# A change to a kernel

A Trainium2 kernel in raw Bass. Each change is traced through the code before it is run; then its result is given, and at the end why.

## The inputs

From the reference program:

~~~python
D_MODEL = 1024
BATCH = 1
SEQ = 1024
DEPTH = 2
DEC_BATCH = 8
DEC_SEQ = 8
PAST_LEN = 8192
PAGE_SIZE = 128
HEAD_DIM = 64
A_WIDTH = D_MODEL // 4
B_WIDTH = D_MODEL // 2
C_WIDTH = D_MODEL - A_WIDTH - B_WIDTH
A_HEADS = A_WIDTH // HEAD_DIM
B_HEADS = B_WIDTH // HEAD_DIM
B_KV_HEADS = B_HEADS // 2
C_HEADS = C_WIDTH // HEAD_DIM
MIX_WIDTH = A_WIDTH + B_WIDTH + C_WIDTH
IDX_HEADS = 8
IDX_DIM = 64
TOPK_MAX = 256
Q_BLOCK = 128
ROT_DIM = HEAD_DIM // 4
ROPE_THETA = 500000.0
MLSTM_CHUNK = 64
DECAY_LORA = 64
AAA_LORA = 64
GATE_LORA = 128
RWKV_LN_EPS = 64e-5
NORM_EPS = 1e-6
D_FF = ((8 * D_MODEL + 767) // 768) * 256
A_SPLITS = (A_WIDTH, A_WIDTH, A_WIDTH, A_WIDTH, 2 * A_HEADS)
B_SPLITS = (B_WIDTH, B_KV_HEADS * HEAD_DIM, B_KV_HEADS * HEAD_DIM,
            IDX_HEADS * IDX_DIM, IDX_DIM, IDX_HEADS)
C_SPLITS = (C_WIDTH, C_WIDTH, C_WIDTH, DECAY_LORA, AAA_LORA, GATE_LORA)
A_PROJ = sum(A_SPLITS)
B_PROJ = sum(B_SPLITS)
C_PROJ = sum(C_SPLITS)
~~~

The reference program's inputs, by name, type and shape:

~~~text
x_prompt: float32 [1, 1024, 1024]
x_sample: float32 [8, 8, 1024]
cache_k: float32 [2, 640, 128, 4, 64]
cache_v: float32 [2, 640, 128, 4, 64]
cache_idx_k: float32 [2, 640, 128, 64]
state_mlstm_C: float32 [2, 8, 4, 64, 64]
state_mlstm_n: float32 [2, 8, 4, 64]
state_mlstm_m: float32 [2, 8, 4]
state_rwkv_shift: float32 [2, 8, 1024]
state_rwkv_S: float32 [2, 8, 4, 64, 64]
page_table: int32 [8, 64]
norm_mix: float32 [2, 1024]
w_in: float32 [2, 1024, 3664]
mlstm_gate_b: float32 [2, 8]
mlstm_norm: float32 [2, 256]
rwkv_mu: float32 [2, 1024]
rwkv_w0: float32 [2, 256]
rwkv_w2: float32 [2, 64, 256]
rwkv_a0: float32 [2, 256]
rwkv_a2: float32 [2, 64, 256]
rwkv_g2: float32 [2, 128, 256]
rwkv_k_k: float32 [2, 256]
rwkv_k_a: float32 [2, 256]
rwkv_r_k: float32 [2, 4, 64]
rwkv_ln_w: float32 [2, 256]
rwkv_ln_b: float32 [2, 256]
w_out: float32 [2, 1024, 1024]
norm_ffn: float32 [2, 1024]
w_gate: float32 [2, 1024, 2816]
w_up: float32 [2, 1024, 2816]
w_down: float32 [2, 2816, 1024]
norm_final: float32 [1024]
~~~

## The kernel

This version passes the check below. Parts that the changes do not touch are left out, as marked.

~~~python
from contextlib import ExitStack
import math
import numpy as np
import concourse.bass as bass
from concourse import mybir
F32 = mybir.dt.float32
U32 = mybir.dt.uint32
I32 = mybir.dt.int32
ALU = mybir.AluOpType
ACT = mybir.ActivationFunctionType
AX = mybir.AxisListType.X
P = 128
# ... lines 13 to 16 left out
DB = 8
DT = 8
NS = DB * DT
# ... lines 20 to 31 left out
TOPK = 256
PAGE = 128
NPAGES = 64
PAST = NPAGES * PAGE
HALF = PAST // 2
# ... lines 37 to 53 left out
class Stage:
# ... lines 55 to 60 left out
    def sb(self, name, shape, dt=F32):
        return self.ctx.enter_context(self.nc.sbuf_tensor(name, shape, dt, allow_name_mangling=True))
    def ps(self, name, shape):
        return self.ctx.enter_context(self.nc.psum_tensor(name, shape, F32, allow_name_mangling=True))
    def sem(self, name):
        s = self.nc.alloc_semaphore(name=f"{name}_{self.nc.next_id()}")
        self.sems.append(s)
        return s
# ... lines 69 to 78 left out
    def __init__(self, eng, sem, base=0):
        self.eng, self.sem, self.base, self.n = eng, sem, base, 0
# ... lines 81 to 89 left out
def all_rows(ap, n=P):
    return ap.partition_broadcast(n)
# ... lines 92 to 105 left out
def stage_project(nc, l, io, sc, const):
    NCH = len(PROJ_CHUNKS)
    NPLAIN, NROT, NTURNED = 5, 2, 11
    with Stage(nc) as st:
# ... lines 110 to 123 left out
        pt = [st.ps(f"pt{i}", [P, 4, P]) for i in range(2)]
        g_loaded, sumsq, root, normed, xT_psum, xT_ready, chunk_done, chunk_out, chain_s, rotated, turned, turned_out, t_stored = (st.sem(n) for n in (
# ... lines 126 to 128 left out
        x_loaded, c_loaded, stored = ([st.sem(f"{n}{b}") for b in range(2)] for n in ("x_loaded", "cs_loaded", "stored"))
        with nc.Block() as block:
# ... lines 131 to 256 left out
            def _(pe):
                ident = const["ident"][:, :]
# ... lines 259 to 300 left out
        with nc.Block() as block:
            @block.sync
            def _(sp):
# ... lines 304 to 308 left out
                for name, k in (("k", "k"), ("v", "v"), ("idx_k", "ik")):
                    flat = "o b t h d -> (o b t) (h d)" if name != "idx_k" else "o b t d -> (o b t) d"
# ... lines 311 to 317 left out
def stage_mlstm(nc, l, io, sc, const):
    H1 = HD + 1
    CHAINED = 21
    def group(seqs, W, tiles, row0, tag):
        G, L = seqs, W // seqs
        with Stage(nc) as st:
# ... lines 324 to 339 left out
            r = st.sb("rows", [AH, 4, W])
# ... lines 341 to 345 left out
            qk = st.sb("qkT", [HD, 8, W])
# ... lines 347 to 364 left out
            pS = st.ps("p_scores", [P, 512])
# ... lines 366 to 369 left out
            ident = const["ident"]
            loaded = st.sem("loaded")
# ... lines 372 to 414 left out
            T = min(tiles, 4)
            def body(i):
                S_ = st.sem
# ... lines 418 to 421 left out
                kw_r, st_p, chain_s, ms_r, rt_r, og_e, y_r = S_("kw_ready"), S_("state_psum"), S_("dve_chain"), S_("ms"), S_("root"), S_("og_exp"), S_("y_ready")
# ... lines 423 to 432 left out
                with nc.Block() as block:
# ... lines 434 to 527 left out
                    def _(dve):
                        def tile(t, b_):
# ... lines 530 to 552 left out
                            for bb in range(G):
                                s = slice(bb * L, (bb + 1) * L)
                                dve.tensor_tensor_scan(b[:, s], const["ones"][0:AH, 0:L], fr[:, 3, s], 0.0, ALU.mult, ALU.add)
                                last = dve.tensor_tensor_scan(m[:, s], fr[:, 3, s], ir[:, s], mp[:, bb:bb + 1], ALU.add, ALU.max)
# ... lines 557 to 625 left out
            stored = st.sem("stored")
# ... lines 627 to 656 left out
def stage_rwkv(nc, l, io, sc, const):
    CHAINED = 30
    def group(seqs, W, tiles, row0, tag):
# ... lines 660 to 665 left out
        with Stage(nc) as st:
# ... lines 667 to 695 left out
            X = st.sb("X", [P, CH, W])
# ... lines 697 to 709 left out
            ident = const["ident"]
# ... lines 711 to 717 left out
            loaded = st.sem("loaded")
            zeroed = st.sem("zeroed")
# ... lines 720 to 757 left out
            T = min(tiles, 4)
            def body(i):
                S_ = st.sem
# ... lines 761 to 765 left out
                var_r, std_r, y_r, chain_s, msk_r = (S_(n) for n in ("var", "std", "y_ready", "dve_chain", "masked"))
# ... lines 767 to 1038 left out
            stored = st.sem("stored")
# ... lines 1040 to 1061 left out
def stage_prompt_dsa(nc, l, io, sc, const):
    STRUCK = -3e38
    ROUNDS = TOPK // 8
    with Stage(nc) as st:
# ... lines 1066 to 1072 left out
        acc = st.sb("score", [P, SEQ])
# ... lines 1074 to 1080 left out
        ps = [st.ps(f"ps{b}", [P, 2, 512]) for b in range(2)]
        pt = st.ps("pt", [P, 2, 4, P])
        po = [st.ps(f"po{b}", [P, 512]) for b in range(2)]
        ident = const["ident"]
        k_loaded, ik_loaded, v_loaded, idx_p, idx_r, idx_used, s_p, s_r, mx_r, p_r, pt_p, pt_r, o_p, o_r, chain_s = (st.sem(n) for n in (
            "k_loaded", "ik_loaded", "v_loaded", "idx_psum", "idx_relu", "idx_added", "s_psum", "s_ready", "max_ready", "p_ready", "pT_psum", "pT_ready", "o_psum", "o_ready", "dve_chain"))
        q_loaded, stored = ([st.sem(f"{n}{b}") for b in range(2)] for n in ("q_loaded", "stored"))
        def seen(i):
            N = (i + 1) * P
            return N, [(c, min(512, N - c)) for c in range(0, N, 512)]
        def flat(bank):
            return bank[:, :, :].rearrange("p a n -> p (a n)")
        with nc.Block() as block:
# ... lines 1094 to 1113 left out
            def _(pe):
# ... lines 1115 to 1127 left out
                def score(i, h):
# ... lines 1129 to 1164 left out
            def _(act):
                def relus(i):
                    N = seen(i)[0]
# ... lines 1168 to 1174 left out
                for i in range(NT):
                    N = seen(i)[0]
                    if i + 1 < NT:
                        relus(i + 1)
                    for h in range(BH):
# ... lines 1180 to 1183 left out
                        act.activation(pr[h % 2][:, 0:N], s[h % 2][:, 0:N], ACT.Exp, bias=mx[:, 1, h:h + 1], scale=HD ** -0.5,
                                       accum_out=mx[:, 2, h:h + 1]).then_inc(p_r, 1)
# ... lines 1186 to 1190 left out
            def _(dve):
# ... lines 1192 to 1208 left out
                def strike(i, n):
                    N = seen(i)[0]
# ... lines 1211 to 1213 left out
                def make_bias(i):
                    N = seen(i)[0]
# ... lines 1216 to 1220 left out
                def mask_and_max(i, h):
                    H, N = BH * i + h, seen(i)[0]
# ... lines 1223 to 1252 left out
OFFS = 16
# ... lines 1254 to 1257 left out
def stage_sample_index(nc, l, io, sc, const):
    table = io["cache_idx_k"].rearrange("l n (c o) d -> (l n c) (o d)", o=OFFS)
    RING = 8
# ... lines 1261 to 1263 left out
    with Stage(nc) as st:
# ... lines 1265 to 1275 left out
        rows = [st.sb(f"row{b}", [DT, 2, HALF]) for b in range(2)]
        pt = [st.ps(f"pt{b}", [P, 4, P]) for b in range(2)]
# ... lines 1278 to 1280 left out
        pf = st.sb("pages_f", [P, 2 * DB])
        ident = const["ident"]
        chain_s = st.sem("dve_chain")
        loaded = st.sem("loaded")
# ... lines 1285 to 1308 left out
                chain(dve.tensor_scalar(pf[:, :], pf[:, :], float(RUNS), const["lbase"][:, 0:1], ALU.mult, ALU.add))
                for j in range(2):
                    dve.tensor_scalar(const["runs"][:, :, j], pf[:, :], const["sub"][:, j:j + 1], None, ALU.add)
                chain(dve.tensor_scalar(const["lbase"][:, :], const["lbase"][:, :], float(io["cache_k"].shape[1] * RUNS), None, ALU.add))
        st.close_sems()
        with nc.Fori(0, DB - U + 1, U) as b:
            (idx_r, q_r, kt_p, kt_r, i_p, i_r, w_p, w_r) = (st.sem(n) for n in (
                "idx_ready", "q_ready", "kT_psum", "kT_ready", "idx_psum", "relu_ready", "sum_psum", "sum_ready"))
            got = [st.sem(f"got{n}") for n in range(RING)]
            stored = [st.sem(f"stored{n}") for n in range(2)]
            with nc.Block() as block:
                @block.gpsimd
                def _(pool):
                    pool.wait_ge(idx_r, 1)
                    for g in range(4 * U):
                        if g >= RING:
                            pool.wait_ge(kt_p, 2 * (g - RING) + 2)
                        pool.indirect_dma_start(ring[g % RING][:, :], None, table,
                                                bass.IndirectOffsetOnAxis(ap=idx[:, g // 4, g % 4:g % 4 + 1], axis=0)).then_inc(got[g % RING], 16)
                @block.sync
                def _(sp):
                    for u in range(U):
                        sp.wait_ge(w_r, STEPS * (u + 1))
                        for f in range(2):
                            sp.dma_start(sc["score"][bass.ds((b + u) * DT + f * NS, DT), :], rows[u % 2][:, f, :]).then_inc(stored[u % 2], 16)
                        sp.dma_start(sc["score_new"][bass.ds((b + u) * DT, DT), :], rown[u % 2][:, :]).then_inc(stored[u % 2], 16)
# ... lines 1335 to 1337 left out
                def _(pe):
                    def turn(M):
                        g = M // 2
                        if M % 2 == 0:
                            pe.wait_ge(got[g % RING], 16 * (g // RING + 1))
                        if M >= 2:
                            pe.wait_ge(kt_r, M - 1)
# ... lines 1345 to 1347 left out
                        ins.then_inc(kt_p, 1)
                    def score(u, s):
# ... lines 1350 to 1352 left out
                        if s == 0:
                            pe.wait_ge(q_r, u + 1)
                            ins = pe.matmul(pi[J % 2][0:HD, 0:NS], iq[u % 2][0:HD, 0, :, :].rearrange("p h t -> p (h t)"), ikn[:, :], start=True, stop=True)
                        else:
                            pe.wait_ge(kt_r, M + 1)
# ... lines 1358 to 1395 left out
                def _(dve):
                    def copy_kt(M):
                        dve.wait_ge(kt_p, M + 1)
# ... lines 1399 to 1401 left out
                        dve.tensor_copy(kt[M % 2][:, :, :], pt[M % 2][:, :, :]).then_inc(kt_r, 1)
# ... lines 1403 to 1415 left out
                    def lay_queries(u):
# ... lines 1417 to 1423 left out
                        dve.tensor_copy(pk[u % 2][:, :, :].rearrange("p a t -> p (a t)"), pka[:, bass.ds(b + u, 1), :].rearrange("p o t -> p (o t)")).then_inc(q_r, 1)
# ... lines 1425 to 1441 left out
def stage_sample_select(nc, l, io, sc, const):
    BITS = 31
    N = HALF + NS
    with Stage(nc) as st:
        s = st.sb("s", [P, N])
        hit = st.sb("hit", [P, N])
        eq = st.sb("eq", [P, N])
        ones = st.sb("ones_row", [P, HALF])
        bit = st.sb("bit", [P, BITS], I32)
        bit_f = st.sb("bit_value", [P, BITS])
        thr = st.sb("thr", [P, 1], I32)
        cand = st.sb("cand", [P, 1], I32)
        keep = st.sb("keep", [P, 1], I32)
        zero = st.sb("zero", [P, 1])
# ... lines 1456 to 1462 stand in the diff
            "loaded", "filled", "counted", "total", "final_counted", "final_total", "ranked", "rank_total", "ends_ready", "table_ready", "stored", "dve_chain"))
        pair, below = const["masks"][:, HALVES, :], const["masks"][:, SECOND_HALF, :]
        new_bias = const["new_bias"]
        with nc.Block() as block:
            @block.sync
            def _(sp):
                for q in range(4):
                    sp.dma_start(s[:, q * 1024:(q + 1) * 1024], sc["score"][:, q * 1024:(q + 1) * 1024]).then_inc(loaded, 16)
                sp.dma_start(bit[:, :], io["bits"]).then_inc(loaded, 16)
                sp.dma_start(bit_f[:, :], io["bit_values"]).then_inc(loaded, 16)
# ... lines 1473 to 1480 stand in the diff
                sp.wait_ge(stored, 64)
            @block.tensor
            def _(pe):
                for k in range(BITS + 1):
# ... lines 1485 to 1490 left out
                pe.matmul(pfin[:, 3:4], below, s[:, HALF - 1:HALF], start=True, stop=True)
                pe.matmul(pfin[:, 4:5], pair, s[:, HALF - 1:HALF], start=True, stop=True).then_inc(rank_p, 1)
            @block.vector
            def _(dve):
                chain = Chain(dve, chain_s)
                def count(k, value):
                    dve.tensor_scalar(hit[:, :], s[:, :], value, 0.0, ALU.is_ge, ALU.add, accum_out=cnt[:, k:k + 1]).then_inc(counted, 1)
# ... lines 1498 to 1503 stand in the diff
                count(0, zero[:, 0:1])
                chain(dve.tensor_scalar(thr[:, :], ptot[:, 0:1], TOPK - 0.5, -1.0, ALU.is_lt, ALU.mult))
                for k in range(BITS):
                    chain(dve.tensor_tensor(cand[:, :], thr[:, :], bit[:, k:k + 1], ALU.bitwise_xor))
                    count(k + 1, cand[:, :].bitcast(F32))
                    chain(dve.scalar_tensor_tensor(out=keep[:, :], in0=ptot[:, k + 1:k + 2], scalar=TOPK - 0.5, in1=bit_f[:, k:k + 1], op0=ALU.is_ge, op1=ALU.mult))
# ... lines 1510 to 1512 left out
                dve.tensor_scalar(eq[:, 0:HALF], s[:, 0:HALF], t, 0.0, ALU.is_equal, ALU.add, accum_out=fin[:, 1:2]).then_inc(fin_c, 1)
# ... lines 1514 to 1520 left out
                rank = s
                chain(dve.tensor_tensor_scan(rank[:, 0:HALF], ones[:, :], eq[:, 0:HALF], 0.0, ALU.mult, ALU.add))
                chain(dve.scalar_tensor_tensor(out=eq[:, 0:HALF], in0=rank[:, 0:HALF], scalar=lim[:, 1:2], in1=eq[:, 0:HALF], op0=ALU.is_le, op1=ALU.mult))
                chain(dve.tensor_tensor(eq[:, 0:HALF], eq[:, 0:HALF], hit[:, 0:HALF], ALU.add))
                dve.tensor_tensor_scan(rank[:, 0:HALF], ones[:, :], eq[:, 0:HALF], 0.0, ALU.mult, ALU.add).then_inc(ranked, 1)
                dve.wait_ge(ranked, 1)
                chain(dve.tensor_tensor_scan(rank[0:NS, n], ones[0:NS, 0:NS], eq[0:NS, n], 0.0, ALU.mult, ALU.add))
                chain(dve.scalar_tensor_tensor(out=eq[0:NS, n], in0=rank[0:NS, n], scalar=lim[0:NS, 2:3], in1=eq[0:NS, n], op0=ALU.is_le, op1=ALU.mult))
                chain(dve.tensor_tensor(eq[0:NS, n], eq[0:NS, n], hit[0:NS, n], ALU.add))
                dve.tensor_scalar(new_bias[:, 0:NS], eq[0:NS, n], -1.0, -NEG, ALU.add, ALU.mult)
# ... lines 1531 to 1541 stand in the diff
    KW = KVH * HD
# ... lines 1543 to 1570 stand in the diff
        kn = st.sb("k_new", [P, 2, NS])
        vn = st.sb("v_new", [NS, KW])
        qd = st.sb("q_diag", [P, 2, GQ * STEP])
        qf = st.sb("q_rows", [P, 2, R])
        pd = st.sb("p_diag", [P, 2, GQ * STEP])
        pn = st.sb("p_new", [NS, R])
        kt = [st.sb(f"kT{b}", [P, 2, TOPK]) for b in range(2)]
        bias = st.sb("bias", [P, NKEY])
        held = st.sb("held", [P, 1])
        S = [st.sb(f"S{b}", [P, NKEY]) for b in range(2)]
        mx = [st.sb(f"mx{b}", [P, 4]) for b in range(2)]
        om = st.sb("o_masked", [R, KVH, HD])
        osum = st.sb("o_sum", [R, HD])
        o = [st.sb(f"o{b}", [R, HD]) for b in range(2)]
        pt = [st.ps(f"pt{b}", [P, 2, TOPK]) for b in range(2)]
        pS = [st.ps(f"pS{b}", [P, 512]) for b in range(2)]
# ... lines 1587 to 1597 stand in the diff
        n_q = lambda t, q: t[:, :, q * R:(q + 1) * R]
        diag = lambda t: t[:, :, :].rearrange("p a (q x) -> p a q x", x=STEP)
# ... lines 1600 to 1607 stand in the diff
                for g in range(QGROUPS):
                    sp.wait_ge(y_r, g + 1)
                    for q in range(GQ):
                        row = SEQ + g * GQ + q
                        sp.dma_start(sc["y"][row:row + 1, AW:AW + BW].rearrange("o (h d) -> (o h) d", d=HD), o[g % 2][q * BH:(q + 1) * BH, :]).then_inc(stored[g % 2], 16)
                for b in range(2):
# ... lines 1614 to 1647 stand in the diff
                    if n >= 2:
                        pe.wait_ge(kt_r, n - 1)
                    for f in range(2):
                        for a in range(2):
                            ins = pe.transpose(pt[n % 2][:, a, f * P:(f + 1) * P], kb[q][:, f, a * P:(a + 1) * P], ident[:, :])
                    ins.then_inc(kt_p, 1)
                def score(g, q):
                    n = g * GQ + q
                    pe.wait_ge(kt_r, n + 1)
                    for a in range(2):
                        ins = pe.matmul(pS[g % 2][:, 0:TOPK], n_q(qd, q)[:, a, :], kt[n % 2][:, a, :], start=(q == 0 and a == 0), stop=(q == GQ - 1 and a == 1))
                    ins.then_inc(qk, 1)
                def scores(g):
                    pe.wait_ge(q_r, g + 1)
                    if g:
                        pe.wait_ge(mx_r, g)
                    pe.matmul(pb[:, 0:NS + 1], masks[0:NS, ROWS_OF + g, :], const["new_bias"][:, :], start=True, stop=True).then_inc(bias_p, 1)
# ... lines 1665 to 1671 left out
                def values(g):
                    pe.wait_ge(e_r, g + 1)
                    if g:
                        pe.wait_ge(pd_r, g)
                    for f in range(2):
                        pe.transpose(pP[:, f, :], S[g % 2][:, f * P:(f + 1) * P], ident[:, :])
                    pe.transpose(pP[0:NS, 2, :], S[g % 2][:, TOPK:NKEY], ident[:, :]).then_inc(pT_p, 1)
                    pe.wait_ge(pd_r, g + 1)
                    if g:
                        pe.wait_ge(y_r, g)
                    out = pO[:, :, :].rearrange("r k d -> r (k d)")
                    for q in range(GQ):
                        pe.wait_ge(got_v[q], 32 * (g + 1))
                        for f in range(2):
# ... lines 1686 to 1691 stand in the diff
                    if g:
                        values(g - 1)
                values(QGROUPS - 1)
            @block.scalar
            def _(act):
                def turn_in(g, q):
                    n = g * GQ + q
                    act.wait_ge(kt_p, n + 1)
                    if n >= 2:
                        act.wait_ge(qk, n - 1)
                    act.activation(kt[n % 2][:, :, :], pt[n % 2][:, :, :], ACT.Copy).then_inc(kt_r, 1)
                def exps(g):
                    act.wait_ge(mx_r, g + 1)
                    act.activation(S[g % 2][:, :], S[g % 2][:, :], ACT.Exp, bias=mx[g % 2][:, 1:2], scale=HD ** -0.5, accum_out=mx[g % 2][:, 2:3]).then_inc(e_r, 1)
                for g in range(QGROUPS):
                    for q in range(GQ):
                        turn_in(g, q)
                        if g and q == 0:
                            exps(g - 1)
                exps(QGROUPS - 1)
# ... lines 1712 to 1753 stand in the diff
                    for e in range(2):
                        r = slice(HD * e, HD * e + HD)
                        for a in range(2):
                            src = qs[r, 2 * a:2 * a + 2, g * GQ:(g + 1) * GQ].rearrange("p j q -> p q j")
                            c = 4 * a + 2 * e
                            dve.tensor_copy(diag(qd)[r, a, :, c:c + 2], src)
                            ins = dve.tensor_copy(qf[r, a, :].rearrange("p (q h) -> p q h", h=BH)[:, :, c:c + 2], src)
                    ins.then_inc(q_r, 1)
                def mask_slots(g):
                    dve.wait_ge(bias_p, g + 1)
# ... lines 1764 to 1766 left out
                def mask_and_max(g):
                    dve.wait_ge(qk, (g + 1) * GQ)
                    if g >= 2:
                        dve.wait_ge(pT_p, g - 1)
                    chain(dve.tensor_tensor_reduce(S[g % 2][:, :], pS[g % 2][:, 0:NKEY], bias[:, :], 1.0, STRUCK_OUT, ALU.add, ALU.max, mx[g % 2][:, 0:1]))
                    dve.tensor_scalar(mx[g % 2][:, 1:2], mx[g % 2][:, 0:1], -HD ** -0.5, None, ALU.mult).then_inc(mx_r, 1)
                def place_probs(g):
                    dve.wait_ge(pT_p, g + 1)
                    if g:
                        dve.wait_ge(o_p, g)
                    dve.tensor_copy(diag(pd)[:, :, :, 0:BH], pP[:, 0:2, :].rearrange("p f (q h) -> p f q h", h=BH))
                    dve.tensor_copy(pn[:, :], pP[0:NS, 2, :]).then_inc(pd_r, 1)
                def finish(g):
                    b = g % 2
                    chain(dve.reciprocal(mx[b][:, 3:4], mx[b][:, 2:3]))
                    dve.wait_ge(o_p, g + 1)
                    chain(dve.tensor_tensor(om[:, :, :], pO[:, :, :], masks[:, KV_OF, 0:KVH].unsqueeze(2).to_broadcast([R, KVH, HD]), ALU.mult))
                    chain(dve.tensor_reduce(osum[:, :], om[:, :, :].rearrange("p k d -> p d k"), AX, ALU.add))
# ... lines 1785 to 1807 stand in the diff
                place_probs(QGROUPS - 1)
                finish(QGROUPS - 1)
def stage_mix_out(nc, l, io, sc, const, nT):
    with Stage(nc) as st:
# ... lines 1812 to 1820 left out
        pt = [st.ps(f"pt{i}", [P, 4, P]) for i in range(4)]
        w_loaded, g_loaded, yT_psum, yT_ready, mixed, x_new, sumsq, root, chain_s, normed, nT_psum, nT_ready = (st.sem(n) for n in (
            "w_loaded", "g_loaded", "yT_psum", "yT_ready", "mixed", "x_new", "sumsq", "root", "dve_chain", "normed", "nT_psum", "nT_ready"))
        y_loaded, x_loaded, stored = ([st.sem(f"{n}{b}") for b in range(2)] for n in ("y_loaded", "x_loaded", "stored"))
        with nc.Block() as block:
            @block.sync
            def _(sp):
# ... lines 1828 to 1843 left out
                sp.dma_start(g[:, :], all_rows(layer(io["norm_ffn"], l)[0, :])).then_inc(g_loaded, 16)
# ... lines 1845 to 1853 left out
            def _(pe):
                ident = const["ident"][:, :]
# ... lines 1856 to 1884 left out
            def _(act):
                def turn_in(t, b, first=False):
# ... lines 1887 to 1889 left out
                    act.activation(yT[b][:, 4:8, :], pt[1][:, :, :], ACT.Copy).then_inc(yT_ready, 1)
                def norm(t, b):
                    act.wait_ge(x_new, 2 * t)
                    act.activation(sq[:, :], x[b][:, :], ACT.Square, accum_out=stat[:, 0:1]).then_inc(sumsq, 1)
# ... lines 1894 to 1896 left out
                    act.activation(nT[:, 4:8, bass.ds((t - 1) * P, P)], pt[3][:, :, :], ACT.Copy).then_inc(nT_ready, 1)
# ... lines 1898 to 1905 left out
            def _(dve):
                def turn_in(t, b, first=False):
# ... lines 1908 to 1910 left out
                    dve.tensor_copy(yT[b][:, 0:4, :], pt[0][:, :, :]).then_inc(yT_ready, 1)
# ... lines 1912 to 1918 left out
                def turn_out(t):
                    dve.wait_ge(nT_psum, 2 * t - 1)
                    dve.tensor_copy(nT[:, 0:4, bass.ds((t - 1) * P, P)], pt[2][:, :, :]).then_inc(nT_ready, 1)
# ... lines 1922 to 1940 left out
def ffn_up(nc, l, io, sc, const, nT, w_down, wd_loaded):
    NC = len(FF_COLS)
    with Stage(nc) as st:
# ... lines 1944 to 1951 left out
        gate_done, up_done, exped, gate_out, used, chain_s = (st.sem(n) for n in (
            "gate_done", "up_done", "exped", "gate_out", "used", "dve_chain"))
        stored = [st.sem(f"stored{b}") for b in range(2)]
# ... lines 1955 to 2010 left out
def ffn_down(nc, l, io, sc, const, w, w_loaded):
    with Stage(nc) as st:
# ... lines 2013 to 2015 left out
        h_loaded, x_loaded, stored = ([st.sem(f"{n}{b}") for b in range(2)] for n in ("h_loaded", "x_loaded", "stored"))
# ... lines 2017 to 2019 left out
        with nc.Block() as block:
            @block.sync
            def _(sp):
                def load(t, b):
                    sp.dma_start(h[b][:, :, :], hT[:, :, bass.ds(t * P, P)]).then_inc(h_loaded[b], 16)
# ... lines 2025 to 2074 left out
def stage_final(nc, io, sc, const):
    with Stage(nc) as st:
# ... lines 2077 to 2080 left out
        def body(i, rows, out):
# ... lines 2082 to 2084 left out
            chain_s = st.sem("dve_chain")
            normed = st.sem("normed")
            stored = st.sem("stored")
            with nc.Block() as block:
                @block.sync
                def _(sp):
                    sp.dma_start(x[:, :], rows_at(sc["x"], i * P)).then_inc(x_loaded, 16)
                    sp.dma_start(g[:, :], all_rows(io["norm_final"])).then_inc(x_loaded, 16)
                    sp.wait_ge(normed, 1)
                    sp.dma_start(out, sq[0:rows, :]).then_inc(stored, 16)
                    sp.wait_ge(stored, 16)
                @block.scalar
                def _(act):
                    act.wait_ge(x_loaded, 32)
                    act.activation(sq[:, :], x[:, :], ACT.Square, accum_out=stat[:, 0:1]).then_inc(sumsq, 1)
# ... lines 2100 to 2112 left out
INPUTS = ['x_prompt', 'x_sample', 'cache_k', 'cache_v', 'cache_idx_k', 'state_mlstm_C', 'state_mlstm_n',
# ... lines 2114 to 2122 left out
def stage_start(nc, io, sc, const):
    with Stage(nc) as st:
        filled = st.sem("filled")
        laid = st.sem("laid")
        with nc.Block() as block:
            @block.vector
            def _(dve):
# ... lines 2130 to 2132 left out
                dve.memset(const["lbase"][:, :], 0.0).then_inc(filled, 1)
            @block.sync
            def _(sp):
                sp.dma_start(sc["x"][0:SEQ, :], io["x_prompt"].rearrange("b t n -> (b t) n")).then_inc(laid, 16)
                sp.dma_start(sc["x"][SEQ:SEQ + NS, :], io["x_sample"].rearrange("b t n -> (b t) n")).then_inc(laid, 16)
                sp.dma_start(const["ident"][:, :], io["ident"]).then_inc(laid, 16)
                sp.dma_start(const["masks"][:, :, :], io["masks"].rearrange("m p n -> p m n")).then_inc(laid, 16)
                sp.dma_start(const["sub"][:, :], io["sub"]).then_inc(laid, 16)
                sp.dma_start(const["slots"][:, :], io["slots"]).then_inc(laid, 16)
# ... lines 2142 to 2144 left out
def build(nc, io):
    sc = {}
    for name, shape in (("x", (ROWS, D)), ("pa", (ROWS, A_PROJ)), ("v", (ROWS, KVH * HD)), ("iw", (ROWS, IH)),
                        ("pc", (ROWS, C_PROJ)), ("prev", (ROWS + 1, C_PROJ)), ("k", (ROWS, KVH * HD)),
# ... lines 2149 to 2155 stand in the diff
    sc["ikT"] = sc["turned"][10]
    with ExitStack() as ctx:
        const = {}
        for name, shape in (("ident", [P, P]), ("eps", [P, 1]), ("ones", [P, P]), ("lneps", [P, 1]),
                            ("masks", [P, NMASK, P])):
            const[name] = ctx.enter_context(nc.sbuf_tensor("c_" + name, shape, F32))
        const["lbase"] = ctx.enter_context(nc.sbuf_tensor("c_lbase", [P, 1], F32))
# ... lines 2163 to 2165 left out
        const["slots"] = ctx.enter_context(nc.sbuf_tensor("c_slots", [P, NSLOT], F32))
# ... lines 2167 to 2182 left out
    return np.concatenate([np.cos(ang), np.sin(ang)], axis=1).astype(np.float32)
# ... lines 2184 to 2220 left out
HALVES = 26
SECOND_HALF = 27
ROWS_OF = 28
NMASK = ROWS_OF + QGROUPS
# ... lines 2225 to 2233 stand in the diff
    from concourse.bass_utils import run_bass_kernel_spmd as _run
    nc = _bacc.Bacc("TRN2", target_bir_lowering=False, num_devices=1)
    arrays, io = {}, {}
    host = {name: np.ascontiguousarray(inputs[name]) for name in INPUTS}
    host["rope"] = rope_table()
    host["ident"] = np.eye(P, dtype=np.float32)
    bits = 1 << np.arange(30, -1, -1)
# ... lines 2241 to 2247 stand in the diff
    host["pages"] = np.ascontiguousarray(np.broadcast_to(pages, (NPAGES // 2, 4, 2 * DB)).reshape(P, 2 * DB))
    host["sub"] = (np.arange(P)[:, None] % 4 + 4 * np.arange(2)[None, :]).astype(np.float32)
    for name, a in host.items():
        arrays["in_" + name] = a
        io[name] = nc.dram_tensor("in_" + name, a.shape, mybir.dt.from_np(a.dtype), kind="ExternalInput").ap()
    for name, shape in OUTPUTS:
        io[name] = nc.dram_tensor("out_" + name, shape, F32, kind="ExternalOutput").ap()
# ... lines 2255 to 2257 left out
~~~

## The check

Each version is built for the chip and then run in the instruction-level simulator with its race detector on. The run must end, and the outputs must be finite and agree with the reference within bounds. A version can fail by a data race, a semaphore race, a deadlock, NaN or inf, wrong values, a read of memory that it has not written, or a refusal by the build. The simulator fills memory that was never written with NaN and refuses most reads of bytes that still belong to an earlier tile. The race detector takes semaphore waits and drains, with what follows from them, as order. Queue order serves between TensorE's matmuls and transposes, except in the row-tile case below; on another engine it does not order a compute instruction's write after an earlier compute instruction's read, whatever the distance. It also counts as data races, when nothing orders them, two engines on one PSUM bank and 32-partition quadrant, reads included; two matmuls from different row tiles of one tiling mode into one bank and quadrant; and two Pool instructions in which different Q7 cores both read or both write the same 16 partitions, the cores being counted from each operand's start partition. A wait on an engine's compute instruction covers its earlier compute instructions. Most reads of SBUF or PSUM bytes last written under another tensor's name are refused, padding included.

## Change 1, to the kernel above

~~~diff
--- before.py
+++ after.py
@@ -1456,7 +1456,7 @@
         cnt = st.sb("counts", [P, BITS + 1])
         fin = st.sb("above_equal", [P, 2])
         lim = st.sb("limits", [P, 5])
-        ends = st.sb("page_ends", [P, NPAGES // 2])
+        ends = st.sb("page_ends", [P, NPAGES // 2 + 1])
         ptot = st.ps("total", [P, 512])
         pfin = st.ps("final", [P, 8])
         loaded, filled, counted, total, fin_c, fin_p, ranked, rank_p, ends_r, table_r, stored, chain_s = (st.sem(n) for n in (
@@ -1473,8 +1473,8 @@
                 sp.dma_start(s[0:NS, HALF:], sc["score_new"]).then_inc(loaded, 16)
                 ranks = sc["ranks"].rearrange("(q f g) k -> f q (g k)", f=2, g=NPAGES // 2)
                 sp.wait_ge(ends_r, 1)
-                for f in range(2):
-                    sp.dma_start(sc["page_counts"][:, f * NPAGES // 2:(f + 1) * NPAGES // 2], ends[f * NS:(f + 1) * NS, :]).then_inc(stored, 16)
+                sp.dma_start(sc["page_counts"][:, 0:NPAGES // 2 + 1], ends[0:NS, :]).then_inc(stored, 16)
+                sp.dma_start(sc["page_counts"][:, NPAGES // 2 + 1:], ends[NS:P, 1:]).then_inc(stored, 16)
                 sp.wait_ge(table_r, 1)
                 for f in range(2):
                     sp.dma_start(ranks[f], eq[f * NS:(f + 1) * NS, 0:HALF]).then_inc(stored, 16)
@@ -1498,6 +1498,7 @@
                     dve.wait_ge(total, k + 1)
                 dve.memset(ones[:, :], 1.0)
                 dve.memset(zero[:, :], 0.0)
+                dve.memset(ends[:, 0:1], 0.0)
                 dve.memset(s[NS:P, HALF:], STRUCK_OUT)
                 dve.wait_ge(loaded, 112)
                 chain(dve.tensor_tensor(s[0:NS, HALF:], s[0:NS, HALF:], const["masks"][0:NS, CAUSAL_QK8, 0:NS], ALU.add))
@@ -1531,11 +1532,12 @@
                 dve.wait_ge(rank_p, 1)
                 dve.tensor_copy(new_bias[:, NS:NS + 1], pfin[0:NS, 4:5])
                 chain(dve.tensor_copy(lim[:, 3:4], pfin[:, 3:4]))
-                dve.tensor_scalar(ends[:, :], rank[:, 0:HALF].rearrange("p (g k) -> p g k", k=PAGE)[:, :, PAGE - 1], lim[:, 3:4], None, ALU.add).then_inc(ends_r, 1)
-                dve.scalar_tensor_tensor(out=eq[:, 0:HALF], in0=rank[:, 0:HALF], scalar=lim[:, 3:4], in1=eq[:, 0:HALF], op0=ALU.add, op1=ALU.mult).then_inc(table_r, 1)
+                dve.tensor_scalar(ends[:, 1:], rank[:, 0:HALF].rearrange("p (g k) -> p g k", k=PAGE)[:, :, PAGE - 1], lim[:, 3:4], None, ALU.add).then_inc(ends_r, 1)
+                dve.tensor_scalar(eq[:, 0:HALF], rank[:, 0:HALF], lim[:, 3:4], None, ALU.add).then_inc(table_r, 1)
 GQ = 16
 QGROUPS = NS // GQ
-NSLOT = 4 + TOPK + 2 * NS
+NSLOT = 2 + TOPK
+PAGE_PART = 32
 def stage_sample_attend(nc, l, io, sc, const):
     tk = io["cache_k"].rearrange("l n s h d -> (l n s) (h d)")
     tv = io["cache_v"].rearrange("l n s h d -> (l n s) (h d)")
@@ -1543,28 +1545,25 @@
     R = GQ * BH
     NKEY = TOPK + NS
     STEP = R + BH
-    CH2 = 2
-    NCHUNK = 2 * QGROUPS
+    NB = 4
+    BATCHES = NS // NB
     slots = const["slots"]
-    r_col, r1_col = slots[:, 0:2], slots[:, 2:4]
-    slot_row = slots[:, 4:4 + TOPK]
-    query_row = slots[:, 4 + TOPK:NSLOT].rearrange("p (g f q) -> p g f q", g=QGROUPS, f=2)
+    r1_col = slots[:, 0:2]
+    slot_row = slots[:, 2:2 + TOPK]
     with Stage(nc) as st:
-        ends = st.sb("page_counts", [P, NS, NPAGES])
-        picked = st.sb("page_picked", [P, NS, NPAGES])
-        pt_i = st.sb("page_table_i", [P, DB, NPAGES], I32)
-        pt_f = st.sb("page_code", [P, DB, NPAGES])
-        dpt = st.sb("page_steps", [P, DB, DT, NPAGES])
-        code = st.sb("slot_code", [P, QGROUPS, 2, GQ])
-        code_i = st.sb("slot_code_i", [P, QGROUPS, 2, GQ], I32)
-        page_i = st.sb("slot_page", [P, QGROUPS, 2, GQ], I32)
-        phys_i = st.sb("slot_phys", [P, QGROUPS, 2, GQ], I32)
-        base = st.sb("slot_base", [P, QGROUPS, 2, GQ])
-        r_idx = st.sb("rank_idx", [P, QGROUPS, 2, GQ], U32)
-        off = st.sb("slot_offset", [P, QGROUPS, 2, GQ])
-        k_idx = st.sb("kv_idx", [P, QGROUPS, 2, GQ], U32)
+        rk = st.sb("page_ranks", [NPAGES, NS, PAGE])
+        cn = st.sb("page_counts", [NS, NPAGES + 1])
+        cT = st.sb("counts_by_page", [NPAGES, 2, NS])
+        pg_i = st.sb("page_i", [NPAGES, DB], I32)
+        part_i = st.sb("page_parts_i", [NPAGES, 2, DB], I32)
+        part = st.sb("page_parts", [NPAGES, DB, 2])
+        past = [st.sb(f"past{b}", [NPAGES, TOPK]) for b in range(2)]
+        pick = [st.sb(f"page_of_slot{b}", [NPAGES, TOPK]) for b in range(2)]
+        seen = st.sb("seen", [P, PAGE])
+        off = st.sb("slot_offset", [P, NS, 2])
+        phys = st.sb("slot_page", [P, NS, 2])
+        k_idx = st.sb("kv_idx", [P, NS, 2], U32)
         lrow = st.sb("layer_row", [P, 1])
-        found = [st.sb(f"rank_rows{b}", [P, GQ, PAGE]) for b in range(CH2)]
         kb = [st.sb(f"k_sel{n}", [P, 2, KW]) for n in range(GQ)]
         vb = [st.sb(f"v_sel{n}", [P, 2, KW]) for n in range(GQ)]
         qs = st.sb("q_all", [P, 4, NS])
@@ -1587,11 +1586,14 @@
         pb = st.ps("p_bias", [P, 512])
         pP = st.ps("p_probT", [P, 3, P])
         pO = st.ps("p_out", [R, KVH, HD])
+        shared = [pt[0][:, :, :].rearrange("p a n -> p (a n)"), pt[1][:, :, :].rearrange("p a n -> p (a n)"), pS[0][:, :], pS[1][:, :]]
+        FB = len(shared)
+        p_found = [v[:, 0:2 * PAGE].rearrange("p (f k) -> p f k", f=2) for v in shared]
+        p_page = [v[:, 2 * PAGE:2 * PAGE + 2] for v in shared]
         ident, masks = const["ident"], const["masks"]
-        (loaded, t_loaded, zeroed, r_ready, off_r, k_ready, bias_p, q_r, kt_p, kt_r, qk, mx_r, e_r, pT_p, pd_r, v_used, o_p, y_r, chain_s) = (st.sem(n) for n in (
-            "loaded", "table_loaded", "zeroed", "rank_idx_ready", "offset_ready", "kv_idx_ready", "bias_psum", "q_ready", "kT_psum", "kT_ready", "k_used",
+        (loaded, t_loaded, zeroed, turned_c, parted, pick_r, found_p, found_u, k_ready, bias_p, q_r, kt_p, kt_r, qk, mx_r, e_r, pT_p, pd_r, v_used, o_p, y_r, chain_s) = (st.sem(n) for n in (
+            "loaded", "table_loaded", "zeroed", "counts_turned", "parted", "pick_ready", "found_psum", "found_used", "kv_idx_ready", "bias_psum", "q_ready", "kT_psum", "kT_ready", "k_used",
             "mx_ready", "exp_ready", "pT_psum", "p_diag_ready", "v_used", "o_psum", "y_ready", "dve_chain"))
-        got_r = [st.sem(f"got_ranks{b}") for b in range(CH2)]
         got_k = [st.sem(f"got_k{n}") for n in range(GQ)]
         got_v = [st.sem(f"got_v{n}") for n in range(GQ)]
         stored = [st.sem(f"stored{b}") for b in range(2)]
@@ -1600,8 +1602,11 @@
         with nc.Block() as block:
             @block.sync
             def _(sp):
-                sp.dma_start(ends[:, :, :].rearrange("p q g -> p (q g)"), all_rows(sc["page_counts"].rearrange("q g -> (q g)"))).then_inc(t_loaded, 16)
-                sp.dma_start(pt_i[:, :, :].rearrange("p b g -> p (b g)"), all_rows(io["page_table"].rearrange("b g -> (b g)"))).then_inc(t_loaded, 16)
+                sp.dma_start(cn[:, :], sc["page_counts"]).then_inc(t_loaded, 16)
+                sp.dma_start(pg_i[:, :], io["page_cols"]).then_inc(t_loaded, 16)
+                for n in range(2):
+                    h = NS // 2
+                    sp.dma_start(rk[:, n * h:(n + 1) * h, :], sc["ranks"].rearrange("(q g) k -> g q k", g=NPAGES)[:, n * h:(n + 1) * h, :]).then_inc(t_loaded, 16)
                 sp.dma_start(kn[:, :, :], sc["kT"][:, :, SEQ:SEQ + NS].rearrange("a p n -> p a n")).then_inc(loaded, 16)
                 sp.dma_start(qs[:, :, :], sc["qT"][:, :, SEQ:SEQ + NS].rearrange("a p n -> p a n")).then_inc(loaded, 16)
                 sp.dma_start(vn[:, :], sc["v"][SEQ:SEQ + NS, :]).then_inc(loaded, 16)
@@ -1614,34 +1619,31 @@
                     sp.wait_ge(stored[b], 16 * GQ * QGROUPS // 2)
             @block.gpsimd
             def _(pool):
-                def rank_rows(c):
-                    g, f = c // 2, c % 2
-                    if c >= CH2:
-                        pool.wait_ge(off_r, c - CH2 + 1)
-                    for q in range(GQ):
-                        pool.indirect_dma_start(found[c % CH2][:, q, :], None, sc["ranks"],
-                                                bass.IndirectOffsetOnAxis(ap=r_idx[:, g, f, q:q + 1], axis=0)).then_inc(got_r[c % CH2], 16)
                 def rows_of(g, table, tiles, got, freed):
                     for q in range(GQ):
+                        n = g * GQ + q
+                        if q % NB == 0:
+                            pool.wait_ge(k_ready, n // NB + 1)
                         if g:
                             pool.wait_ge(freed, (g - 1) * GQ + q + 1)
                         for f in range(2):
                             pool.indirect_dma_start(tiles[q][:, f, :], None, table,
-                                                    bass.IndirectOffsetOnAxis(ap=k_idx[:, g, f, q:q + 1], axis=0)).then_inc(got[q], 16)
-                pool.wait_ge(r_ready, 1)
-                rank_rows(0)
-                rank_rows(1)
+                                                    bass.IndirectOffsetOnAxis(ap=k_idx[:, n, f:f + 1], axis=0)).then_inc(got[q], 16)
                 for g in range(QGROUPS):
-                    if g + 1 < QGROUPS:
-                        rank_rows(2 * g + 2)
-                        rank_rows(2 * g + 3)
-                    pool.wait_ge(k_ready, g + 1)
                     rows_of(g, tk, kb, got_k, kt_p)
-                    if g:
-                        rows_of(g - 1, tv, vb, got_v, v_used)
-                rows_of(QGROUPS - 1, tv, vb, got_v, v_used)
+                    rows_of(g, tv, vb, got_v, v_used)
             @block.tensor
             def _(pe):
+                def find(n):
+                    pe.wait_ge(pick_r, n + 1)
+                    if n >= FB:
+                        pe.wait_ge(found_u, n - FB + 1)
+                    for f in range(2):
+                        s = pick[n % 2][:, f * P:(f + 1) * P]
+                        pe.matmul(p_found[n % FB][:, f, :], s, rk[:, n, :], start=True, stop=True)
+                        for m in range(2):
+                            ins = pe.matmul(p_page[n % FB][:, f:f + 1], s, part[:, n // DT, m:m + 1], start=(m == 0), stop=(m == 1))
+                    ins.then_inc(found_p, 1)
                 def turn(g, q):
                     n = g * GQ + q
                     pe.wait_ge(got_k[q], 32 * (g + 1))
@@ -1686,6 +1688,14 @@
                             ins = pe.matmul(out, n_q(pd, q)[:, f, :], vb[q][:, f, :], start=(q == 0 and f == 0), stop=False)
                         ins.then_inc(v_used, 1)
                     pe.matmul(out, pn[:, :], vn[:, :], start=False, stop=True).then_inc(o_p, 1)
+                pe.wait_ge(t_loaded, 64)
+                for n in range(2):
+                    ins = pe.transpose(pP[0:NPAGES, n, 0:NS], cn[:, n:n + NPAGES], ident[0:NS, 0:NS])
+                ins.then_inc(turned_c, 1)
+                pe.wait_ge(parted, 1)
+                for n in range(NS):
+                    find(n)
+                pe.wait_ge(found_u, NS)
                 pe.wait_ge(loaded, 48)
                 for g in range(QGROUPS):
                     scores(g)
@@ -1712,42 +1722,32 @@
             @block.vector
             def _(dve):
                 chain = Chain(dve, chain_s)
-                def find_pages():
-                    dve.wait_ge(t_loaded, 32)
-                    chain(dve.tensor_copy(pt_f[:, :, :], pt_i[:, :, :]))
-                    chain(dve.scalar_tensor_tensor(out=pt_f[:, :, :], in0=pt_f[:, :, :], scalar=float(NPAGES), in1=slot_row[:, 0:NPAGES].unsqueeze(1).to_broadcast([P, DB, NPAGES]),
-                                                   op0=ALU.mult, op1=ALU.add))
-                    dve.memset(dpt[:, :, :, NPAGES - 1], 0.0)
-                    every = [P, DB, DT, NPAGES - 1]
-                    chain(dve.tensor_tensor(dpt[:, :, :, 0:NPAGES - 1], pt_f[:, :, 1:NPAGES].unsqueeze(2).to_broadcast(every),
-                                            pt_f[:, :, 0:NPAGES - 1].unsqueeze(2).to_broadcast(every), ALU.subtract))
+                def page_parts():
+                    dve.wait_ge(t_loaded, 64)
+                    dve.tensor_scalar(part_i[:, 0, :], pg_i[:, :], -PAGE_PART, None, ALU.bitwise_and)
+                    chain(dve.tensor_scalar(part_i[:, 1, :], pg_i[:, :], PAGE_PART - 1, None, ALU.bitwise_and))
+                    for n in range(2):
+                        dve.tensor_copy(part[:, :, n], part_i[:, n, :])
+                    rows = float(io["cache_k"].shape[1] * PAGE)
+                    dve.tensor_scalar(lrow[:, :], const["lbase"][:, :], float(OFFS), -rows, ALU.mult, ALU.add)
+                    dve.wait_ge(turned_c, 1)
+                    dve.tensor_copy(cT[:, :, :], pP[0:NPAGES, 0:2, 0:NS]).then_inc(parted, 1)
+                    dve.wait_ge(parted, 1)
+                def pick_pages(n):
+                    if n >= 2:
+                        dve.wait_ge(found_p, n - 1)
+                    chain(dve.tensor_scalar(past[n % 2][:, :], slot_row[0:NPAGES, :], cT[:, 0, n:n + 1], None, ALU.is_ge))
+                    dve.scalar_tensor_tensor(out=pick[n % 2][:, :], in0=slot_row[0:NPAGES, :], scalar=cT[:, 1, n:n + 1], in1=past[n % 2][:, :], op0=ALU.is_lt, op1=ALU.mult).then_inc(pick_r, 1)
+                def find_offsets(n):
+                    dve.wait_ge(found_p, n + 1)
                     for f in range(2):
-                        chain(dve.scalar_tensor_tensor(out=picked[:, :, :].rearrange("p q g -> p (q g)"), in0=ends[:, :, :].rearrange("p q g -> p (q g)"),
-                                                       scalar=r_col[:, f:f + 1], in1=dpt[:, :, :, :].rearrange("p b t g -> p (b t g)"), op0=ALU.is_le, op1=ALU.mult))
-                        chain(dve.tensor_reduce(code[:, :, f, :], picked[:, :, :].rearrange("p (g q) n -> p g q n", q=GQ), AX, ALU.add))
-                    first = pt_f[:, :, 0].rearrange("p (g b) -> p g b", b=GQ // DT)
-                    for f in range(2):
-                        last = dve.tensor_tensor(code[:, :, f, :].rearrange("p g (b t) -> p g b t", t=DT), code[:, :, f, :].rearrange("p g (b t) -> p g b t", t=DT),
-                                                 first.unsqueeze(3).to_broadcast([P, QGROUPS, GQ // DT, DT]), ALU.add)
-                    chain(last)
-                    flat = lambda t: t[:, :, :, :].rearrange("p g f q -> p (g f q)")
-                    chain(dve.tensor_copy(flat(code_i), flat(code)))
-                    dve.tensor_scalar(flat(page_i), flat(code_i), NPAGES - 1, None, ALU.bitwise_and)
-                    dve.tensor_scalar(flat(phys_i), flat(code_i), 6, None, ALU.logical_shift_right)
-                    rows = float(io["cache_k"].shape[1] * PAGE)
-                    chain(dve.tensor_scalar(lrow[:, :], const["lbase"][:, :], float(OFFS), -rows, ALU.mult, ALU.add))
-                    dve.tensor_tensor(flat(r_idx), flat(page_i), slots[:, 4 + TOPK:NSLOT], ALU.add).then_inc(r_ready, 1)
-                    chain(dve.tensor_scalar(flat(base), flat(phys_i), float(PAGE), lrow[:, 0:1], ALU.mult, ALU.add))
-                def find_offsets(c):
-                    g, f = c // 2, c % 2
-                    dve.wait_ge(got_r[c % CH2], 16 * GQ * (c // CH2 + 1))
-                    t = found[c % CH2]
-                    chain(dve.scalar_tensor_tensor(out=t[:, :, :], in0=t[:, :, :], scalar=r1_col[:, f:f + 1], in1=slot_row[:, 0:PAGE].unsqueeze(1).to_broadcast([P, GQ, PAGE]),
-                                                   op0=ALU.is_equal, op1=ALU.mult))
-                    dve.tensor_reduce(off[:, g, f, :], t[:, :, :], AX, ALU.add).then_inc(off_r, 1)
-                    if f:
-                        dve.wait_ge(off_r, c + 1)
-                        dve.tensor_tensor(k_idx[:, g, :, :], base[:, g, :, :], off[:, g, :, :], ALU.add).then_inc(k_ready, 1)
+                        chain(dve.tensor_scalar(seen[:, :], p_found[n % FB][:, f, :], r1_col[:, f:f + 1], 0.0, ALU.is_lt, ALU.add, accum_out=off[:, n, f:f + 1]))
+                    dve.tensor_copy(phys[:, n, :], p_page[n % FB]).then_inc(found_u, 1)
+                def place_rows(b):
+                    q = slice(b * NB, (b + 1) * NB)
+                    dve.wait_ge(found_u, (b + 1) * NB)
+                    chain(dve.scalar_tensor_tensor(out=phys[:, q, :], in0=phys[:, q, :], scalar=float(PAGE), in1=off[:, q, :], op0=ALU.mult, op1=ALU.add))
+                    dve.tensor_scalar(k_idx[:, q, :], phys[:, q, :], lrow[:, 0:1], None, ALU.add).then_inc(k_ready, 1)
                 def place_queries(g):
                     if g:
                         dve.wait_ge(qk, g * GQ)
@@ -1785,23 +1785,27 @@
                     if g >= 2:
                         dve.wait_ge(stored[b], 16 * GQ * (g // 2))
                     dve.tensor_scalar(o[b][:, :], osum[:, :], mx[b][:, 3:4], None, ALU.mult).then_inc(y_r, 1)
-                find_pages()
                 dve.memset(qd[:, :, :], 0.0)
                 dve.memset(qf[:, :, :], 0.0)
                 dve.memset(pd[:, :, :], 0.0).then_inc(zeroed, 1)
                 dve.wait_ge(zeroed, 1)
-                dve.wait_ge(loaded, 48)
-                place_queries(0)
-                for c in range(4):
-                    find_offsets(c)
+                page_parts()
+                pick_pages(0)
+                pick_pages(1)
+                for n in range(NS):
+                    find_offsets(n)
+                    if n + 2 < NS:
+                        pick_pages(n + 2)
+                    if n % NB == NB - 1:
+                        place_rows(n // NB)
+                    if n == GQ:
+                        dve.wait_ge(loaded, 48)
+                        place_queries(0)
                 for g in range(QGROUPS):
                     mask_slots(g)
                     mask_and_max(g)
                     if g + 1 < QGROUPS:
                         place_queries(g + 1)
-                    if g + 2 < QGROUPS:
-                        find_offsets(2 * g + 4)
-                        find_offsets(2 * g + 5)
                     if g:
                         place_probs(g - 1)
                         finish(g - 1)
@@ -2149,7 +2153,7 @@
                         ("ik", (ROWS, HD)), ("turned", (11, P, ROWS)),
                         ("y", (ROWS, D)),
                         ("nT", (P, KT, ROWS)), ("hT", (FT, P, ROWS)),
-                        ("score", (P, HALF)), ("score_new", (NS, NS)), ("ranks", (NS * NPAGES, PAGE)), ("page_counts", (NS, NPAGES))):
+                        ("score", (P, HALF)), ("score_new", (NS, NS)), ("ranks", (NS * NPAGES, PAGE)), ("page_counts", (NS, NPAGES + 1))):
         sc[name] = nc.dram_tensor("scratch_" + name, shape, F32).ap()
     for name, rows in (("qT", slice(0, 4)), ("kT", slice(4, 6)), ("iqT", slice(6, 10))):
         sc[name] = sc["turned"][rows]
@@ -2225,9 +2229,7 @@
 def slot_table():
     p = np.arange(P)[:, None]
     n = np.arange(TOPK)[None, :]
-    query = np.broadcast_to(np.arange(NS).reshape(QGROUPS, 1, GQ) * NPAGES, (QGROUPS, 2, GQ)).reshape(1, 2 * NS)
-    parts = [p, p + P, p + 1, p + P + 1]
-    parts += [np.broadcast_to(v, (P, v.shape[1])) for v in (n, query)]
+    parts = [p + 1, p + P + 1, np.broadcast_to(n, (P, TOPK))]
     return np.ascontiguousarray(np.concatenate(parts, axis=1).astype(np.float32))
 def kernel(**inputs):
     import concourse.bacc as _bacc
@@ -2241,7 +2243,7 @@
     host["bits"] = np.ascontiguousarray(np.broadcast_to(bits, (P, 31)).astype(np.int32))
     host["bit_values"] = host["bits"].astype(np.float32)
     host["slots"] = slot_table()
-    host["page_table"] = np.ascontiguousarray(inputs["page_table"])
+    host["page_cols"] = np.ascontiguousarray(np.asarray(inputs["page_table"]).T)
     host["zeros"] = np.zeros((P - NS, D), np.float32)
     host["masks"] = mask_tables()
     pages = np.asarray(inputs["page_table"]).reshape(DB, 2, NPAGES // 2).transpose(2, 0, 1).reshape(NPAGES // 2, 1, 2 * DB)
~~~

### Trace

1. Hunks in order.
- Select: `ends` grows to [128, 33]; `page_counts` stores split 0:33 and 33:65; new `dve.memset(ends[:, 0:1], 0.0)`; `ends[:, 1:]` written; `eq` becomes rank plus `lim[:, 3:4]`.
- Constants: `NSLOT` = 258, `PAGE_PART` = 32, `NB` = 4.
- Attend SBUF: new `rk`, `cn`, `cT`, `pg_i`, `part_i`, `part`, `past`, `pick`, `seen`, `phys`; `off`, `k_idx` reshaped.
- PSUM: `p_found`, `p_page` are views of `pt[0]`, `pt[1]`, `pS[0]`, `pS[1]`.
- Semaphores: `turned_c`, `parted`, `pick_r`, `found_p`, `found_u` added; `r_ready`, `off_r`, `got_r` removed.
- Sync: four loads on `t_loaded`.
- Pool: `rank_rows` removed; `k_ready` wait per four queries; V gathers follow K of the same group.
- PE: `find`, two transposes into `pP`.
- DVE: `page_parts`, `pick_pages`, `find_offsets`, `place_rows`, new main order.
- Host: `page_counts` (64, 65), `slot_table`, `page_cols`.

2. Select stage. Is the `ends` memset ordered before the store? It comes earlier on DVE than the instruction that increments `ends_r`, and a wait covers earlier instructions; `sp.wait_ge(ends_r, 1)` closes it. Shapes: [64, 33] and [64, 32]; four stores still give `stored` 64. The new `eq` write no longer reads `eq`. Its last earlier reader of `eq[:, 0:HALF]` is the scan, closed by `dve.wait_ge(ranked, 1)`. `lim[:, 3:4]` is chained.

3. Values. `cn[q, g]` is the count before page g, column g+1 the count through it. Transposing `cn[:, n:n + 64]` gives `cT[g, 0, q]` and `cT[g, 1, q]`. `pick[g, r]` is 1 where before ≤ r < through, one page per slot. The matmul `pick.T @ rk[:, n, :]` gives that page's cumulative ranks; counting values below r+1 gives the first offset whose rank reaches r+1, the selected key. `p_page` sums high and low parts. `phys*128 + off + lrow` is the old row. For slots past the total, `pick` is zero, `p_found` is 0, `off` = 128, `phys` = 0, so row `lrow + 128`: inside the table, finite, and left to `mask_slots`, whose body is left out. `r1_col = slots[:, 0:2]` and `slot_row` match the new `slot_table`.

4. Space. `rk` takes 64×128×4 = 32 KiB per partition. Removed: `ends`, `picked`, `dpt` at 16 KiB each, `found` 2×8 KiB. SBUF use falls; no PSUM tensor is added.

5. Start-up. `t_loaded` reaches 64 from four DMAs, and PE and DVE both wait for 64. PE transposes into `pP[0:64, n, 0:64]`, increments `turned_c`; DVE waits, copies the written region, increments `parted`; PE waits `parted`, which covers the `part` copies before it. In `page_parts` the chained second `bitwise_and` covers the first. `dve.wait_ge(parted, 1)` orders `cT` and `lrow` for later DVE reads. Integer immediates with `bitwise_and` on I32 are raw-bit operations; -32 as a 32-bit pattern masks the high bits. Later PE writes to `pP` follow `parted` on the PE queue.

6. PSUM flags in `find`. f=0: the `p_found` matmul starts and stops; `p_page` m=0 starts, clearing bits but not data; m=1 adds at column 256. f=1 repeats at columns 128:256 and 257. The Trainium skill, "PSUM — Partial Sum Buffer", states that a first matmul clears the bits of the bank, not its data; no group is left open across another's start. All matmuls use partitions 0:64 for both operands, one row tile.

7. Bank sharing. `find(n)` writes bank n%4 after `found_u >= n-3`, i.e. after `find_offsets(n-4)` finished its reads. n=4 waits 1; n=63 waits 60. DVE reads bank n%4 after `found_p >= n+1`. PE waits `found_u >= 64` before `scores(0)`, so later `pt`/`pS` writes follow all DVE reads; ACT reads of `pt` follow `kt_p`. The views keep the tensors' names.

8. `pick` and `past`. `pick_pages(n)` waits `found_p >= n-1`, so `find(n-2)` has read `pick[n%2]`. Is the `past[n%2]` write ordered after the read in `pick_pages(n-2)`? That read incremented `pick_r` to n-1, `find(n-2)` waited for it, then incremented `found_p`; the chain of waits closes it. Progress: DVE order is pick 0, pick 1, offsets 0, pick 2, offsets 1; PE `find(n)` needs only pick n and offsets n-4, both earlier.

9. `seen`. Each write is wrapped in `chain`. The body of `Chain` is left out; its use (write, then dependent read) shows an increment followed by a wait on `chain_s`. Successive writes are then ordered, and `off[:, n, f]` is complete before `place_rows`. `place_rows(b)` waits `found_u >= 4(b+1)`, covering `phys`; the scalar_tensor_tensor is chained before `k_idx`. `k_ready` ends at 16; Pool waits n//4+1, at most 16.

10. Pool order, deadlock? Pool: K(0), V(0), K(1), V(1). K(g, q) waits `kt_p >= (g-1)*16+q+1`; V(g, q) waits `v_used >= (g-1)*16+q+1`. PE: scores(0), scores(1), values(0), scores(2), values(1), scores(3), values(2), values(3). scores(1) needs K(1), which follows V(0), unblocked at g=0. V(1) needs values(0), which follows scores(1): met. K(2) follows V(1), and scores(2) follows values(0): met. values(0) needs `e_r` 1 (ACT, after turn_in(1, 0)), `pd_r` 1 from `place_probs(0)` in DVE trip g=1, after `mask_and_max(1)` needing `qk >= 32` from scores(1), and `place_queries(2)` needing `qk >= 32`: met. DVE trip 2 `mask_slots(2)` needs scores(2), after values(0); finish(0) lies in trip 1. Trip 3 follows the same pattern. No cycle.

11. Waits met by different increments? `got_k[q]` waits 32(g+1); the next group's DMAs issue only after turn(g, q), which follows that wait. `got_v[q]` is gated likewise by `v_used`. `place_queries(0)` at n=16 follows `zeroed` and `loaded >= 48`. Moving the memsets first leaves them ordered by `zeroed`. `const["lbase"]` is read as before.

12. First reads. `rk`, `cn`, `pg_i` come by DMA from fully written DRAM: `page_counts` columns 0:65 and all `ranks` rows. `p_found` columns 0:256 and `p_page` 256:258 are written on 128 partitions before each read. The `part[:, :, n]` copies write interleaved, disjoint elements.

13. Forecast. No fault follows from the printed lines. The riskiest new access is PE writing the shared banks while DVE reads them, closed by `pe.wait_ge(found_u, n - FB + 1)` and `pe.wait_ge(found_u, NS)`. Remaining risk lies in operand legality of the negative immediate and the single-column matmuls, which the Trainium skill does not say to be refused. A pass is expected.

Verdict before the run: it passes the check (chance of passing: 72 in 100).

### Result

The version passed the check. It also gave the right result on a Trainium2 chip.

## Why change 1 passed

A near version failed with a data race:

~~~text
PsumBankConflict: PSUM bank conflict (core 0): DVE READ(p_found_11177) and the earlier PE WRITE(p_found_11177) both use PSUM bank 4, partitions 0-31, and nothing orders them: the earlier instruction is PE instruction #4008 and engine DVE is only synchronized with PE instructions through #4005.
Prior Instruction I-12229 :  PE Matmult out=[dt.float32@p_found_11177_set+384:[[512, 128], [1, 128]]] in=[dt.float32@page_ranks_11107_set+128:[[8192, 64], [1, 128]], dt.float32@page_of_slot1_11116_set+128:[[256, 64], [1, 128]]] start_tensor_calc=True stop_tensor_calc=True tile_size=(64, 128) tile_position=(0, 0) 
[cut]
~~~

From that version to this one (the hunks that bear on the fault; 3 others are left out):

~~~diff
--- before.py
+++ after.py
@@ -1583,9 +1584,11 @@
         pt = [st.ps(f"pt{b}", [P, 2, TOPK]) for b in range(2)]
         pS = [st.ps(f"pS{b}", [P, 512]) for b in range(2)]
-        pf = st.ps("p_found", [P, 2, 2, PAGE])
         pb = st.ps("p_bias", [P, 512])
         pP = st.ps("p_probT", [P, 3, P])
         pO = st.ps("p_out", [R, KVH, HD])
-        p_phys = pb[:, 256:512].rearrange("p (q f n) -> p q f n", f=2, n=2)
+        shared = [pt[0][:, :, :].rearrange("p a n -> p (a n)"), pt[1][:, :, :].rearrange("p a n -> p (a n)"), pS[0][:, :], pS[1][:, :]]
+        FB = len(shared)
+        p_found = [v[:, 0:2 * PAGE].rearrange("p (f k) -> p f k", f=2) for v in shared]
+        p_page = [v[:, 2 * PAGE:2 * PAGE + 2] for v in shared]
         ident, masks = const["ident"], const["masks"]
         (loaded, t_loaded, zeroed, turned_c, parted, pick_r, found_p, found_u, k_ready, bias_p, q_r, kt_p, kt_r, qk, mx_r, e_r, pT_p, pd_r, v_used, o_p, y_r, chain_s) = (st.sem(n) for n in (
@@ -1634,10 +1637,11 @@
                 def find(n):
                     pe.wait_ge(pick_r, n + 1)
-                    if n >= 2:
-                        pe.wait_ge(found_u, n - 1)
+                    if n >= FB:
+                        pe.wait_ge(found_u, n - FB + 1)
                     for f in range(2):
                         s = pick[n % 2][:, f * P:(f + 1) * P]
-                        pe.matmul(pf[:, n % 2, f, :], s, rk[:, n, :], start=True, stop=True)
-                        ins = pe.matmul(p_phys[:, n, f, :], s, part[:, n // DT, :], start=True, stop=True)
+                        pe.matmul(p_found[n % FB][:, f, :], s, rk[:, n, :], start=True, stop=True)
+                        for m in range(2):
+                            ins = pe.matmul(p_page[n % FB][:, f:f + 1], s, part[:, n // DT, m:m + 1], start=(m == 0), stop=(m == 1))
                     ins.then_inc(found_p, 1)
                 def turn(g, q):
@@ -1692,4 +1696,5 @@
                 for n in range(NS):
                     find(n)
+                pe.wait_ge(found_u, NS)
                 pe.wait_ge(loaded, 48)
                 for g in range(QGROUPS):
@@ -1737,15 +1742,11 @@
                     dve.wait_ge(found_p, n + 1)
                     for f in range(2):
-                        ins = dve.tensor_scalar(seen[:, :], pf[:, n % 2, f, :], r1_col[:, f:f + 1], 0.0, ALU.is_lt, ALU.add, accum_out=off[:, n, f:f + 1])
-                        if f == 0:
-                            chain(ins)
-                    ins.then_inc(found_u, 1)
-                    dve.wait_ge(found_u, n + 1)
+                        chain(dve.tensor_scalar(seen[:, :], p_found[n % FB][:, f, :], r1_col[:, f:f + 1], 0.0, ALU.is_lt, ALU.add, accum_out=off[:, n, f:f + 1]))
+                    dve.tensor_copy(phys[:, n, :], p_page[n % FB]).then_inc(found_u, 1)
                 def place_rows(b):
                     q = slice(b * NB, (b + 1) * NB)
-                    chain(dve.tensor_scalar(phys[:, :, :], p_phys[:, q, :, 0], 32.0, None, ALU.mult))
-                    chain(dve.tensor_tensor(phys[:, :, :], phys[:, :, :], p_phys[:, q, :, 1], ALU.add))
-                    chain(dve.scalar_tensor_tensor(out=phys[:, :, :], in0=phys[:, :, :], scalar=float(PAGE), in1=off[:, q, :], op0=ALU.mult, op1=ALU.add))
-                    dve.tensor_scalar(k_idx[:, q, :], phys[:, :, :], lrow[:, 0:1], None, ALU.add).then_inc(k_ready, 1)
+                    dve.wait_ge(found_u, (b + 1) * NB)
+                    chain(dve.scalar_tensor_tensor(out=phys[:, q, :], in0=phys[:, q, :], scalar=float(PAGE), in1=off[:, q, :], op0=ALU.mult, op1=ALU.add))
+                    dve.tensor_scalar(k_idx[:, q, :], phys[:, q, :], lrow[:, 0:1], None, ALU.add).then_inc(k_ready, 1)
                 def place_queries(g):
                     if g:
~~~

The weak point is the PSUM that `find(n)` writes while DVE reads the result of an earlier query. The rule stands in the check and in the Trainium skill, "PSUM — Partial Sum Buffer": two engines on one bank and quadrant collide even at different addresses.

The near version held both slots in `pf = st.ps("p_found", [P, 2, 2, PAGE])`: 512 fp32, one bank. `pe.wait_ge(found_u, n - 1)` guarded only the slot. The message's PE write is `p_found` +384 with `page_ranks` +128 and `page_of_slot1` +128: slot 1, f=1, so `find(1)`. That needs only `pick_r >= 2`. That write, #4008, is the third matmul of `find(1)`, so #4005 is the last matmul of `find(0)`, the one that raises `found_p` to 1. The DVE read is therefore `find_offsets(0)` on slot 0, which waits only for `found_p >= 1`. Nothing orders the two in bank 4. No chip run of the near version is shown; by the same page, such an overlap raises an error and can corrupt reads.

Here `shared` lists `pt[0]`, `pt[1]`, `pS[0]`, `pS[1]`, each 512 fp32, a full bank, indexed `n % FB`. `find(1)` writes another bank than `find_offsets(0)` reads. `pe.wait_ge(found_u, n - FB + 1)` holds `find(n)` until the copy from `p_page`, the last read of `find_offsets(n - 4)`, is done. `pe.wait_ge(found_u, NS)` holds the later `turn` and `score` writes until all 64 reads end.

The trace in hindsight. Step 7 decided it: bank n%4, n=4 waits 1, n=63 waits 60, then `found_u >= 64`; all recount. Step 7 used the views as separate banks without stating the size, 512 fp32 each. Step 3 rested on the left-out body of `mask_slots`, step 9 on the left-out body of `Chain`, step 10 on the left-out part of `scores`; step 5's reading of the -32 immediate was a guess at the builder. The build, the simulator pass and the right result on the chip settle the negative immediate and the single-column matmuls; they settle the empty slots only as far as these inputs have any.

To carry over. When a change pipelines matmul results through PSUM slots that DVE reads, compute each slot's bank: slots inside one 2 KiB bank collide though their columns differ. Where banks are borrowed from other tensors, find the wait that precedes their next write.
